# A change to a kernel

A Trainium2 kernel in Tile for eight cores. Each change is traced through the code before it is run; then its result is given, and at the end why.

## The inputs

From the reference program:

~~~python
D_MODEL = 1024
BATCH = 1
SEQ = 128
DEPTH = 1
DEC_BATCH = 1
DEC_SEQ = 1024
PAST_LEN = 128
GRID_W = 64
N_HEADS = 16
HEAD_DIM = 64
D_RWKV = N_HEADS * HEAD_DIM
D_CONV = D_MODEL
CONV_W = 3
D_DECAY_LORA = 64
D_AAA_LORA = 64
D_GATE_LORA = 128
D_FF = 4 * D_MODEL
N_BRANCH = 2
D_IN_PROJ = 3 * D_RWKV + 2 * D_DECAY_LORA + 2 * D_AAA_LORA + D_GATE_LORA + 3 * D_CONV + N_BRANCH * D_MODEL
EPS = 1e-6
LNX_EPS = 64e-5
kernel_name = 'bidir_rwkv7_shortconv_flow_step'
_drawn_inputs = setup_float32
def setup_float32(seed: int = 0) -> dict:
    key = jax.random.key(0)
    ks = jax.random.split(key, 32)
    def nrm(i, shape, scale):
        return scale * jax.random.normal(ks[i], shape, dtype=jnp.float32)
    st_shape = (DEC_BATCH, DEPTH, N_HEADS, HEAD_DIM, HEAD_DIM)
    return {
        'x_prompt': nrm(0, (BATCH, SEQ, D_MODEL), 1.0),
        'x_sample': nrm(1, (DEC_BATCH, DEC_SEQ, D_MODEL), 1.0),
        'state_rwkv_fwd': nrm(2, st_shape, 0.5),
        'state_rwkv_bwd': nrm(3, st_shape, 0.5),
        'c': nrm(4, (DEC_BATCH, D_MODEL), 1.0),
        'c_ctx': nrm(5, (D_MODEL,), 1.0),
        'norm1_g': 1.0 + nrm(6, (DEPTH, D_MODEL), 0.05),
        'norm2_g': 1.0 + nrm(7, (DEPTH, D_MODEL), 0.05),
        'w_ada': nrm(8, (DEPTH, D_MODEL, 6 * D_MODEL), 0.5 * D_MODEL ** -0.5),
        'b_ada': nrm(9, (DEPTH, 6 * D_MODEL), 0.02),
        'w_in': nrm(10, (DEPTH, D_MODEL, D_IN_PROJ), D_MODEL ** -0.5),
        'w0': -1.0 + nrm(11, (DEPTH, 2, D_RWKV), 0.3),
        'w2': nrm(12, (DEPTH, 2, D_DECAY_LORA, D_RWKV), 0.1),
        'a0': nrm(13, (DEPTH, 2, D_RWKV), 0.1),
        'a2': nrm(14, (DEPTH, 2, D_AAA_LORA, D_RWKV), 0.5 * D_AAA_LORA ** -0.5),
        'g2': nrm(15, (DEPTH, D_GATE_LORA, D_RWKV), D_GATE_LORA ** -0.5),
        'k_k': 0.85 + nrm(16, (DEPTH, D_RWKV), 0.05),
        'k_a': 1.0 + nrm(17, (DEPTH, D_RWKV), 0.05),
        'r_k': nrm(18, (DEPTH, N_HEADS, HEAD_DIM), 0.1),
        'lnx_w': 1.0 + nrm(19, (DEPTH, D_RWKV), 0.05),
        'lnx_b': nrm(20, (DEPTH, D_RWKV), 0.02),
        'conv_w': nrm(21, (DEPTH, CONV_W, D_CONV), CONV_W ** -0.5),
        'w_pa': nrm(22, (DEPTH, D_RWKV, D_MODEL), D_RWKV ** -0.5),
        'w_pb': nrm(23, (DEPTH, D_CONV, D_MODEL), D_CONV ** -0.5),
        'w_o': nrm(24, (DEPTH, D_MODEL, D_MODEL), D_MODEL ** -0.5),
        'w_ff1': nrm(25, (DEPTH, D_MODEL, D_FF), D_MODEL ** -0.5),
        'w_ff2': nrm(26, (DEPTH, D_FF, D_MODEL), D_FF ** -0.5),
        'final_norm_g': 1.0 + nrm(27, (D_MODEL,), 0.05),
    }
def setup_float32(seed=0):
    import zlib
    import numpy as np
    out = dict(_drawn_inputs(seed))
    spreads = {}
    factors = {'state_rwkv_fwd': 8.0,
     'state_rwkv_bwd': 8.0,
     'k_k': 22.925,
     'lnx_w': 8.0,
     'lnx_b': 42.744,
     'norm2_g': 3.048}
    for name, (base, spread) in spreads.items():
        noise = np.random.default_rng([zlib.crc32(name.encode()), seed]).standard_normal(out[name].shape)
        drawn = base * np.exp(spread * noise) if base else spread * noise
        out[name] = __import__('jax').numpy.asarray(drawn.astype(out[name].dtype))
    for name, factor in factors.items():
        out[name] = (out[name] * factor).astype(out[name].dtype)
    return out
def setup_inputs():
    return {k: jnp.asarray(v).astype(jnp.bfloat16) for k, v in setup_float32(0).items()}
~~~

## The kernel

This version passes the check below. Parts that the changes do not touch are left out, as marked.

~~~python
import math
from contextlib import ExitStack
import ml_dtypes
import numpy as np
from concourse import bass, mybir
from concourse.kernels.custom_comms.mesh import (
    tile_mesh_allgather_device,
    tile_mesh_alltoall_device,
)
BF = mybir.dt.bfloat16
F32 = mybir.dt.float32
AF = mybir.ActivationFunctionType
ALU = mybir.AluOpType
GROUPS = [list(range(8))]
AXES = ("core_a", "core_b", "hbm")
C0 = 0.5 * math.exp(-0.5)
LEVELS = (2, 4, 8, 16, 32)
def input_shard_spec():
    return {
        "x_prompt": (None, AXES, None),
        "x_sample": (None, AXES, None),
        "state_rwkv_fwd": (None, None, AXES, None, None),
# ... lines 23 to 29 left out
        "g2": (None, None, AXES),
        "k_k": (None, AXES),
        "k_a": (None, AXES),
        "r_k": (None, AXES, None),
# ... lines 34 to 40 left out
    parts, where, at = [], {}, 0
    def put(name, a):
        nonlocal at
        if a.shape[0] == 64:
            a = np.concatenate([a, a], 0)
        parts.append(a.astype(np.float32))
        where[name] = (at, a.shape[1])
        at += a.shape[1]
# ... lines 49 to 65 left out
def kernel(tc, ins, outs):
    nc = tc.nc
    sync, act, dve, pool, pe = nc.sync, nc.scalar, nc.vector, nc.gpsimd, nc.tensor
    es = ExitStack()
    with es:
        main = es.enter_context(tc.sbuf_pool(name="main", bufs=1))
        class Region:
            def __init__(self, lo, hi):
                self.at, self.hi = lo, hi
            def tile(self, shape, dt, name):
                n = int(np.prod(shape[1:])) * (4 if dt == F32 else 2)
                n = (n + 31) // 32 * 32
                t = main.tile(shape, dt, name=name, tag=name, offset=self.at)
                self.at += n
                assert self.at <= self.hi, (name, self.at, self.hi)
                return t
        A0, B0, C0_, P0, END = 0, 65536, 65536 + 49152, 65536 + 49152 + 65536, 212800
        sb = Region(P0, END)
# ... lines 84 to 88 left out
        def zps(shape, dt=F32):
            return pz.tile(shape, dt, tag="z", name="zps")
        def wps(shape, dt=F32):
            return pw.tile(shape, dt, tag="w", name="wps")
        def cps(shape, dt=F32):
            return pc.tile(shape, dt, tag="c", name="cps")
        pid = sync.partition_id()
        cnp, cw = _constants()
        cdram = nc.inline_tensor(cnp, name="consts")
        cst = sb.tile([128, cnp.shape[1]], BF, name="cst")
        def K(name):
            a, n = cw[name]
            return cst[:, a : a + n]
        vrow = [sb.tile([n, 128], BF, name=f"vrow{i}") for i, n in enumerate((22, 36))]
        vec = sb.tile([128, 72], F32, name="vec")
        eps6 = sb.tile([128, 1], F32, name="eps6")
        epsl = sb.tile([128, 1], F32, name="epsl")
        xT = sb.tile([128, 8, 144], BF, name="xT")
        modall = sb.tile([128, 48, 2], F32, name="modall")
        fng = sb.tile([128, 8], F32, name="fng")
        wada = se.tile([128, 8, 768], BF, name="wada")
        xs = se.tile([128, 1024], BF, name="xs")
        xp = se.tile([16, 1024], BF, name="xp")
        junk2 = se.tile([16, 1024], BF, name="junk2")
        wlo = se.tile([128, 8, 384], BF, name="wlo")
        xall = sx.tile([128, 8, 8, 144], BF, name="xall")
        xhT = se.tile([128, 8, 144], BF, name="xhT")
        xno = se.tile([128, 8, 144], BF, name="xno")
        wz = [(sx if g < 7 else sb).tile([128, 8, 128], BF, name=f"wz{g}") for g in range(8)]
        ET_ = mybir.EngineType
        start = ExitStack()
        start.enter_context(tc.manual_schedule(engines={ET_.SP, ET_.PE, ET_.DVE, ET_.Activation}))
        zero = se.tile([128, 512], BF, name="zero")
        dve.memset(zero[:], 0.0)
        for _ in range(10):
            pwarm = zps([128, 512])
            pe.matmul(pwarm[:], lhsT=zero[:, 0:128], rhs=zero[:], start=True, stop=True)
        dve.memset(eps6[:], 1e-6)
        dve.memset(epsl[:], 64e-5)
        ln_exp = "natural_log_exp_and_others"
        first = act.preload_act_table_set(ln_exp)
        sync.dma_start(out=cst[:, 0:128], in_=cdram[:, 0:128])
        sync.dma_start(out=xs[:], in_=ins["x_sample"][0])
        act.dma_start(out=xp[:], in_=ins["x_prompt"][0])
        w_in3 = ins["w_in"][0].rearrange("(a p) m -> p a m", p=128)
        rows = {}
        at = [0, 0]
        def vload(eng, half, name, ap, n):
            eng.dma_start(out=vrow[half][at[half] : at[half] + n, :], in_=ap)
            rows[name] = 32 * half + at[half]
            at[half] += n
        def by128(ap):
            return ap.rearrange("(a b) -> a b", b=128)
        w2s = sb.tile([128, 128], BF, name="w2s")
        a2s = sb.tile([128, 128], BF, name="a2s")
        g2s = sb.tile([128, 128], BF, name="g2s")
        stl = sb.tile([128, 2, 64], BF, name="stl")
        vload(sync, 0, "c", by128(ins["c"][0]), 8)
        vload(pool, 0, "cx", by128(ins["c_ctx"][:]), 8)
        vload(act, 0, "b_ada", by128(ins["b_ada"][0]), 6)
        sync.dma_start(out=wlo[:], in_=w_in3[:, :, 3072:3456])
        wa = ins["w_ada"][0].rearrange("(a p) m -> p a m", p=128)
        for h in range(2):
            sync.dma_start(out=wada[:, :, 384 * h : 384 * h + 384], in_=wa[:, :, 384 * h : 384 * h + 384])
        vload(act, 1, "g1", by128(ins["norm1_g"][0]), 8)
        vload(act, 1, "g2n", by128(ins["norm2_g"][0]), 8)
        vload(act, 1, "fng", by128(ins["final_norm_g"][:]), 8)
        vload(pool, 1, "w0", ins["w0"][0], 2)
        vload(pool, 1, "a0", ins["a0"][0], 2)
        vload(pool, 1, "k_k", ins["k_k"][:, :], 1)
        vload(pool, 1, "k_a", ins["k_a"][:, :], 1)
        vload(sync, 1, "r_k", ins["r_k"][:].rearrange("o h k -> o (h k)"), 1)
        vload(sync, 1, "lw", ins["lnx_w"][:, :], 1)
        vload(sync, 1, "lb", ins["lnx_b"][:, :], 1)
        vload(sync, 1, "cw", ins["conv_w"][0], 3)
        def V(name, i=0, n=1):
            return vec[:, rows[name] + i : rows[name] + i + n]
        ident = K("ident")
        def vec_in(half):
            n = (22, 36)[half]
            pv = zps([128, 64], BF)
            pe.transpose(pv[:, 0:n], vrow[half][:, :], ident[0:n, 0:n])
            dve.tensor_copy(vec[:, 32 * half : 32 * half + n], pv[:, 0:n])
        vec_in(0)
        cth = sb.tile([128, 16], F32, name="cth")
        dve.tensor_scalar(out=cth[:], in0=vec[:, 0:16], scalar1=-1.0, scalar2=80.0, op0=ALU.mult, op1=ALU.min)
        with tc.issue_after(first.ins):
            act.activation(cth[:], cth[:], AF.Exp)
        dve.tensor_scalar(out=cth[:], in0=cth[:], scalar1=1.0, scalar2=None, op0=ALU.add)
        dve.reciprocal(cth[:], cth[:])
        sc = sb.tile([128, 8, 2], BF, name="sc")
        dve.tensor_tensor(
            out=sc[:].rearrange("p k c -> p c k"),
            in0=cth[:].rearrange("p (c k) -> p c k", c=2),
            in1=vec[:, 0:16].rearrange("p (c k) -> p c k", c=2),
            op=ALU.mult,
        )
        ss = sb.tile([128, 2], F32, name="ss")
        junk = se.tile([128, 1024], BF, name="junk")
        dve.memset(ss[:], 1.0)
        act.activation(junk[:], xs[:], AF.Square, accum_out=ss[:, 0:1])
        dve.scalar_tensor_tensor(out=junk2[:], in0=xp[:], scalar=1.0, in1=xp[:], op0=ALU.mult, op1=ALU.mult, accum_out=ss[0:16, 1:2])
        rs = sb.tile([128, 2], F32, name="rs")
        act.activation(rs[:], ss[:], AF.Ln, bias=eps6[:], scale=1.0 / 1024)
        act.activation(rs[:], rs[:], AF.Exp, scale=-0.5)
        act.preload_act_table_set("exp_and_others")
        xsn = se.tile([128, 1024], BF, name="xsn")
        xpn = se.tile([16, 1024], BF, name="xpn")
        dve.tensor_scalar(out=xsn[:], in0=xs[:], scalar1=rs[:, 0:1], scalar2=None, op0=ALU.mult)
        dve.tensor_scalar(out=xpn[:], in0=xp[:], scalar1=rs[0:16, 1:2], scalar2=None, op0=ALU.mult)
        def xpose(dst, a, b):
            for k0 in (0, 4):
                pt = wps([128, 4, 256], BF)
                for k in range(4):
                    kt = k0 + k
                    pe.transpose(pt[:, k, 0:128], a[:, kt * 128 : kt * 128 + 128], ident)
                    pe.transpose(pt[:, k, 128:144], b[:, kt * 128 : kt * 128 + 128], ident[0:16, 0:16])
                if k0:
                    act.activation(dst[:, k0 : k0 + 4, :], pt[:, :, 0:144], AF.Copy)
                else:
                    dve.tensor_copy(dst[:, k0 : k0 + 4, :], pt[:, :, 0:144])
        xpose(xhT, xsn, xpn)
        pm = zps([128, 6, 2])
        for t in range(6):
            for kt in range(8):
                pe.matmul(pm[:, t, :], lhsT=wada[:, kt, t * 128 : t * 128 + 128], rhs=sc[:, kt, :], start=kt == 0, stop=kt == 7)
        mown = sb.tile([128, 6, 2], F32, name="mown")
        dve.tensor_tensor(out=mown[:], in0=pm[:], in1=V("b_ada", 0, 6).unsqueeze(2).to_broadcast([128, 6, 2]), op=ALU.add)
        with tc.collective(replica_groups=GROUPS, shared_outs=[xall[:], modall[:]], sems=3) as cc:
            r0, r1, r2 = cc.sems
            def send(sem, k0):
                return cc.remote_dma_broadcast_einops(xall[:, :, k0 : k0 + 4, :], xhT[:, k0 : k0 + 4, :], remote_sem=sem, repeat="R p k t -> S p R k t")
            i0 = send(r0, 0)
            im = cc.remote_dma_broadcast_einops(
                modall[:].rearrange("p (r t) c -> p r (t c)", r=8), mown[:].rearrange("p t c -> p (t c)"), remote_sem=r1, repeat="R p f -> S p R f"
            )
            i2 = send(r2, 4)
            cc.wait_inc(r0, i0, acquire=[xall[:, :, 0:4, :]])
            cc.wait_inc(r1, im, acquire=[modall[:]])
            cc.wait_inc(r2, i2, acquire=[xall[:, :, 4:8, :]])
        zbase = [0, 1024, 2048, 4480, 5504, 3456, 6528, 7552]
        def wzload(g):
            sync.dma_start(out=wz[g][:], in_=w_in3[:, :, bass.ds(pid * 128 + zbase[g], 128)])
        vec_in(1)
        dve.tensor_copy(wz[1][:, 0, 0:2], modall[:, 0, :])
        wzload(1)
        sync.dma_start(out=w2s[:], in_=ins["w2"][0].rearrange("d l m -> (d l) m"))
        sync.dma_start(out=a2s[:], in_=ins["a2"][0].rearrange("d l m -> (d l) m"))
        wzload(0)
        sync.dma_start(out=cst[:, 128:], in_=cdram[:, 128:])
        wzload(2)
        sync.dma_start(out=g2s[:], in_=ins["g2"][0])
        sync.dma_start(out=stl[:, 0, :], in_=ins["state_rwkv_fwd"][0, 0].rearrange("h v k -> (h v) k"))
        sync.dma_start(out=stl[:, 1, :], in_=ins["state_rwkv_bwd"][0, 0].rearrange("h v k -> (h v) k"))
        start.close()
        order_sp = ExitStack()
        order_sp.enter_context(tc.manual_schedule(engines={ET_.SP}))
        sh1, sc1, gt1, sh2, sc2, gt2 = [modall[:, 8 * j : 8 * j + 8, :] for j in range(6)]
        m1 = sb.tile([128, 8, 2], F32, name="m1")
        m2 = sb.tile([128, 8, 2], F32, name="m2")
        g1h = sb.tile([128, 8, 2], F32, name="g1h")
        dve.scalar_tensor_tensor(out=m1[:], in0=sc1, scalar=1.0, in1=V("g1", 0, 8).unsqueeze(2).to_broadcast([128, 8, 2]), op0=ALU.add, op1=ALU.mult)
        tok = [slice(0, 128), slice(128, 144)]
        def modulate(eng, out, in_, kt, s):
            if eng is act:
                act.activation(out, in_, AF.Identity, scale=m1[:, kt, s : s + 1], bias=sh1[:, kt, s : s + 1])
            else:
                eng.tensor_scalar(out=out, in0=in_, scalar1=m1[:, kt, s : s + 1], scalar2=sh1[:, kt, s : s + 1], op0=ALU.mult, op1=ALU.add)
        def mod_all(kts, r0, r1, engs):
            for kt, eng in zip(kts, engs):
                v = xall[:, r0:r1, kt, tok[0]]
                modulate(eng, v, v, kt, 0)
        def mod_prompt(kts, engs):
            for kt, eng in zip(kts, engs):
                v = xall[:, :, kt, tok[1]]
                modulate(eng, v, v, kt, 1)
        for kt in range(8):
            for s in range(2):
                modulate(act if s == 0 and kt % 2 else dve, xno[:, kt, tok[s]], xhT[:, kt, tok[s]], kt, s)
        dve.scalar_tensor_tensor(out=m2[:], in0=sc2, scalar=1.0, in1=V("g2n", 0, 8).unsqueeze(2).to_broadcast([128, 8, 2]), op0=ALU.add, op1=ALU.mult)
        dve.tensor_scalar(out=g1h[:], in0=gt1, scalar1=0.5, scalar2=None, op0=ALU.mult)
        lo = sb.tile([128, 3, 144], BF, name="lo")
        lo_at = sb.at
        loall = sb.tile([128, 8, 3, 144], BF, name="loall")
        def low_rank():
            pl = wps([128, 3, 144])
            for j in range(3):
                for kt in range(8):
                    pe.matmul(pl[:, j, :], lhsT=wlo[:, kt, j * 128 : j * 128 + 128], rhs=xno[:, kt, :], start=kt == 0, stop=kt == 7)
            act.activation(lo[:, 0, :], pl[:, 0, :], AF.Tanh)
            act.activation(lo[:, 2, :], pl[:, 2, :], AF.Tanh, scale=0.5)
            dve.tensor_copy(lo[:, 1, :], pl[:, 1, :])
            dve.tensor_scalar(out=lo[:, 2, :], in0=lo[:, 2, :], scalar1=0.5, scalar2=0.5, op0=ALU.mult, op1=ALU.add)
            tile_mesh_allgather_device(
                tc,
                loall[:].rearrange("p r j t -> p r (j t)"),
                lo[:].rearrange("p j t -> p (j t)"),
                "R p f -> S p R f",
                replica_groups=GROUPS,
            )
            dve.tensor_copy(wz[3][:, 0, 0:1], lo[:, 2, 0:1])
            for g in (3, 6, 7, 4, 5):
                wzload(g)
            sync.dma_start(out=wpb[:], in_=w3("w_pb"))
        r_base = Region(A0, A0 + 9216)
        r_conv = Region(A0, A0 + 9216)
        r_kk = Region(A0 + 9216, A0 + 18432)
        r_kk2 = Region(A0 + 9216, A0 + 18432)
        r_bk = Region(A0 + 18432, A0 + 23040)
        r_bk1 = Region(A0 + 23040, A0 + 27808)
        r_th1 = Region(A0 + 23040, A0 + 27808)
        r_ln = Region(A0 + 9216, A0 + 24576)
        r_prep = Region(A0 + 27808, A0 + 51264)
        r_hi = Region(A0 + 51264, B0)
        r_lo = Region(lo_at, lo_at + 6912)
        sm = Region(C0_, P0)
        rT = r_base.tile([128, 1152], BF, name="rT")
        kT = r_base.tile([128, 1152], BF, name="kT")
        kkn = r_base.tile([128, 1152], BF, name="kkn")
        vT = r_base.tile([128, 1152], BF, name="vT")
        upad = r_conv.tile([128, 16, 66], BF, name="upad")
        ppad = r_conv.tile([128, 130], BF, name="ppad")
        cvo = r_conv.tile([128, 1152], BF, name="cvo")
        kk0 = r_kk.tile([128, 1152], BF, name="kk0")
        kks = r_kk.tile([128, 1152], BF, name="kks")
        lnt = r_kk.tile([128, 1152], F32, name="lnt")
        At = r_kk2.tile([128, 36, 64], BF, name="At")
        Kc = [r_kk2.tile([128, 18, 64], BF, name=f"Kc{d}") for d in range(2)]
        Bc, kd = [None, None], [None, None]
        for d, r in ((0, r_bk), (1, r_bk1)):
            Bc[d] = r.tile([128, 18, 64], BF, name=f"Bc{d}")
            kd[d] = r.tile([128, 1152], BF, name=f"kd{d}")
        th1 = [r_prep.tile([128, 18, 66], F32, name="th10"), r_th1.tile([128, 18, 66], F32, name="th11")]
        tha = [r_prep.tile([128, 1152], BF, name=f"tha{d}") for d in range(2)]
        cs = r_prep.tile([128, 18, 66], F32, name="cs")
        ET = r_prep.tile([128, 18, 66], BF, name="ET")
        EN = r_prep.tile([128, 18, 64], BF, name="EN")
        ag = r_prep.tile([128, 1152], BF, name="ag")
        bch = r_prep.tile([128, 1152], BF, name="bch")
        smk = r_hi.tile([128, 18, 66], BF, name="smk")
        cgs = r_hi.tile([128, 8, 3, 144], BF, name="cgs")
        kds_at = r_hi.at
        kds = r_hi.tile([128, 1152], BF, name="kds")
        gout = r_hi.tile([128, 1152], BF, name="gout")
        ccz = sb.tile([128, 1152], BF, name="ccz")
        cgr_at = sb.at
        cgr = sb.tile([128, 8, 3, 144], BF, name="cgr")
        xa_at = sb.at
        xa = sb.tile([128, 8, 144], BF, name="xa")
        xar = sb.tile([128, 8, 144], BF, name="xar")
        Pm = Region(B0 + 18432, B0 + 18432 + 6144).tile([128, 36, 64], BF, name="Pm")
        AR = [sm.tile([128, 18, 2, 64], BF, name=f"AR{d}") for d in range(2)]
        AMall = sm.tile([128, 4, 36, 64], BF, name="AM")
        AM = [AMall[:, j, :, :] for j in range(4)]
        BK = sm.tile([128, 2, 36, 64], BF, name="BK")
        Vt = sm.tile([128, 18, 64], BF, name="Vt")
        AkV = sm.tile([128, 36, 64], BF, name="AkV")
        Gt = sm.tile([128, 36, 64], BF, name="Gt")
        Xm = sm.tile([128, 36, 64], BF, name="Xm")
        Zm = sm.tile([128, 36, 64], BF, name="Zm")
        bon = sm.tile([128, 1152], BF, name="bon")
        PC = sm.tile([128, 36], F32, name="PC")
        sst = sm.tile([128, 20, 2, 64], BF, name="sst")
        Hm, Nm, MT, RG = Xm, AkV, AM[0], AM[2]
        def quad(h):
            return slice(64 * h, 64 * h + 64)
        def ch(t):
            return t[:].rearrange("p (c t) -> p c t", t=64)
        def zpieces(g, evac):
            def piece(r0, n):
                ps = zps([128, 2, 144])
                for kt in range(8):
                    pe.matmul(ps[:], lhsT=wz[g][:, kt, :], rhs=xall[:, r0 : r0 + n, kt, :], start=kt == 0, stop=kt == 7)
                evac(r0, n, ps)
            return [lambda r0=r0: piece(r0, 2) for r0 in (0, 2, 4, 6)]
        def sview(t, r0, n):
            a = r0 * 128 + (128 if r0 >= 4 else 0)
            return t[:, a : a + n * 128].rearrange("p (r t) -> p r t", r=n)
        def pview(t, r0, n):
            return t[:, 512 + r0 * 16 : 512 + (r0 + n) * 16].rearrange("p (r t) -> p r t", r=n)
        def ev_copy(dst):
            def ev(r0, n, ps):
                act.activation(sview(dst, r0, n), ps[:, 0:n, 0:128], AF.Copy)
                act.activation(pview(dst, r0, n), ps[:, 0:n, 128:144], AF.Copy)
            return ev
        tanhs = []
        def ev_copy_dve(dst):
            def ev(r0, n, ps):
                dve.tensor_copy(sview(dst, r0, n), ps[:, 0:n, 0:128])
                dve.tensor_copy(pview(dst, r0, n), ps[:, 0:n, 128:144])
            return ev
        def ev_gate(j):
            def ev(r0, n, ps):
                tanhs.append(act.activation(cgs[:, r0 : r0 + n, j, :], ps[:, 0:n, :], AF.Tanh, scale=0.5))
            return ev
        def ev_u(r0, n, ps):
            dve.tensor_tensor(out=sview(ccz, r0, n), in0=ps[:, 0:n, 0:128], in1=sview(ccz, r0, n), op=ALU.mult)
            dve.tensor_tensor(out=pview(ccz, r0, n), in0=ps[:, 0:n, 128:144], in1=pview(ccz, r0, n), op=ALU.mult)
        def ev_cb(r0, n, ps):
            dve.tensor_tensor(out=cgs[:, r0 : r0 + n, 0, 0:128], in0=ps[:, 0:n, 0:128], in1=sview(cvo, r0, n), op=ALU.mult)
            dve.tensor_tensor(out=cgs[:, r0 : r0 + n, 0, 128:144], in0=ps[:, 0:n, 128:144], in1=pview(cvo, r0, n), op=ALU.mult)
        halves = ((0, 0), (8, 640))
        def rows8(t, col):
            return t[:, col : col + 512].rearrange("p (c t) -> p c t", t=64)
        def conv_in():
            for c, col in halves:
                pool.tensor_copy(upad[:, c : c + 8, 1:65], rows8(ccz, col))
            pool.tensor_copy(ppad[:, 1:129], ccz[:, 512:640])
        def conv_tap(j):
            if j == 1:
                dve.tensor_scalar(out=cvo[:], in0=ccz[:], scalar1=V("cw", 1), scalar2=None, op0=ALU.mult)
                return
            for c, col in halves:
                dve.tensor_scalar(out=rows8(kds, col), in0=upad[:, c : c + 8, j : j + 64], scalar1=V("cw", j), scalar2=None, op0=ALU.mult)
            dve.tensor_scalar(out=kds[:, 512:640], in0=ppad[:, j : j + 128], scalar1=V("cw", j), scalar2=None, op0=ALU.mult)
            dve.tensor_tensor(out=cvo[:], in0=cvo[:], in1=kds[:], op=ALU.add)
        def w3(name):
            return ins[name][0].rearrange("(a p) m -> p a m", p=128)
        wpb = Region(C0_ - 16384, C0_).tile([128, 8, 1024], BF, name="wpb")
        wpa = Region(B0, B0 + 16384).tile([128, 8, 1024], BF, name="wpa")
        wo = Region(B0 + 16384, B0 + 32768).tile([128, 8, 1024], BF, name="wo")
        wf1 = [Region(A0 + 8192 * kt, B0).tile([128, 4096], BF, name=f"wf1_{kt}") for kt in range(8)]
        wf2 = [Region(C0_ + 8192 * i, P0).tile([128, 4, 1024], BF, name=f"wf2_{i}") for i in range(8)]
        def mm1152(lhsT, rhs_sample, rhs_prompt):
            for i in range(2):
                a = wps([128, 512])
                pe.matmul(a[:], lhsT=lhsT, rhs=rhs_sample(i), start=True, stop=True)
                yield a, slice(640 * i, 640 * i + 512)
            b = wps([128, 128])
            pe.matmul(b[:], lhsT=lhsT, rhs=rhs_prompt, start=True, stop=True)
            yield b, slice(512, 640)
        def mmflat(lhsT, t):
            return mm1152(lhsT, lambda i: t[:, 640 * i : 640 * i + 512], t[:, 512:640])
        def lora_mm(wt, d, j):
            rows_ = slice(64 * d, 64 * d + 64)
            return mm1152(
                wt[rows_, :],
                lambda i: loall[rows_, 4 * i : 4 * i + 4, j, 0:128],
                loall[rows_, :, j, 128:144],
            )
        hw0 = sb.tile([128, 4], F32, name="hw0")
        dve.tensor_scalar(out=hw0[:, 0:2], in0=V("w0", 0, 2), scalar1=0.5, scalar2=None, op0=ALU.mult)
        dve.tensor_scalar(out=hw0[:, 2:4], in0=V("a0", 0, 2), scalar1=0.5, scalar2=None, op0=ALU.mult)
        kah = sb.tile([128, 2], F32, name="kah")
        dve.tensor_scalar(out=kah[:, 0:1], in0=V("k_a"), scalar1=0.5, scalar2=None, op0=ALU.mult)
        dve.tensor_scalar(out=kah[:, 1:2], in0=V("k_a"), scalar1=-0.5, scalar2=1.0, op0=ALU.mult, op1=ALU.add)
        pool.memset(smk[:], 1.0)
        pool.memset(smk[:, :, 0:1], 0.0)
        pool.memset(smk[:, :, 65:66], 0.0)
        pool.memset(Pm[:], 0.0)
        def lora_act(d):
            for p, s in lora_mm(w2s, d, 0):
                act.activation(th1[d][:, s.start // 64 : s.stop // 64, 1:65], p[:].rearrange("p (c t) -> p c t", t=64), AF.Tanh, bias=hw0[:, d : d + 1], scale=0.5)
            for p, s in lora_mm(a2s, d, 1):
                last = act.activation(tha[d][:, s], p[:], AF.Tanh, bias=hw0[:, 2 + d : 3 + d], scale=0.5)
            return last
        def prep_a(d):
            t = th1[d]
            dve.tensor_scalar(out=t[:, :, 1:65], in0=t[:, :, 1:65], scalar1=1.0, scalar2=None, op0=ALU.add)
            f = lambda t: t[:].rearrange("p c t -> p (c t)")[:, :: (1 if d == 0 else -1)]
            dve.tensor_tensor_scan(out=f(cs), data0=f(smk), data1=f(t), initial=0.0, op0=ALU.mult, op1=ALU.add)
            act.activation(ET[:], cs[:], AF.Exp, scale=-C0)
            act.activation(EN[:], cs[:, :, 1:65], AF.Exp, scale=C0)
            for u0, u1, s0 in halfspan[d]:
                act.activation(PC[:, u0:u1], cs[:, s0 : s0 + u1 - u0, 64 if d == 0 else 1], AF.Exp, scale=-C0)
        def prep_b(d):
            dve.tensor_scalar(out=ag[:], in0=tha[d][:], scalar1=kah[:, 0:1], scalar2=kah[:, 1:2], op0=ALU.mult, op1=ALU.add)
            dve.tensor_tensor(out=kd[d][:], in0=kT[:], in1=ag[:], op=ALU.mult)
            dve.tensor_scalar(out=ag[:], in0=tha[d][:], scalar1=0.5, scalar2=0.5, op0=ALU.mult, op1=ALU.add)
        def prep_c(d):
            o = 2 * d
            dve.tensor_tensor(out=bch[:], in0=kkn[:], in1=ag[:], op=ALU.mult)
            dve.tensor_tensor(out=AR[d][:, :, 0, :], in0=ch(kkn), in1=ET[:, :, o : o + 64], op=ALU.mult)
            dve.tensor_tensor(out=Bc[d][:], in0=ch(bch), in1=EN[:], op=ALU.mult)
            dve.tensor_tensor(out=AR[d][:, :, 1, :], in0=ch(rT), in1=ET[:, :, 1:65], op=ALU.mult)
            dve.tensor_tensor(out=Kc[d][:], in0=ch(kd[d]), in1=EN[:], op=ALU.mult)
# ... lines 465 to 474 left out
        def slot(c):
            return c if c < 8 else c + 2 if c < 16 else c - 8
        def uc(d, c):
            return uof[(d, slot(c))]
        def pairmm(p, q_lhsT, q_rhs, start=True, stop=True):
            for h in range(2):
                q = quad(h)
                pe.matmul(p(q), lhsT=q_lhsT(q), rhs=q_rhs(q), start=start, stop=stop)
# ... lines 483 to 495 left out
        def am(u0, u1, part):
            return [lambda u=u: st_AM(u, min(4, u1 - u), part) for u in range(u0, u1, 4)]
# ... lines 498 to 513 left out
        def st_Z0(a, b):
            d = unit[a][0]
            n = b - a
            dve.tensor_tensor(out=Zm[:, a:b, :], in0=AM[0][:, a:b, :], in1=K(f"l0t{d}").unsqueeze(1).to_broadcast([128, n, 64]), op=ALU.mult)
            dve.tensor_tensor(out=Zm[:, a:b, :], in0=Zm[:, a:b, :], in1=K("eye2").unsqueeze(1).to_broadcast([128, n, 64]), op=ALU.add)
        def st_X0(u0, u1):
            n = u1 - u0
            p = wps([128, 5, 64], BF)
            for i in range(n):
                for h in range(2):
                    q = quad(h)
                    pe.transpose(p[q, i, :], Zm[q, u0 + i, :], ident[q, q])
            act.activation(Xm[:, u0:u1, :], p[:, 0:n, :], AF.Copy)
        def half(t, m, e):
            return t.rearrange("p u (b e m) -> p u b e m", e=2, m=m)[:, :, :, e, :]
        def half1(t, m, e):
            return t.rearrange("p (b e m) -> p b e m", e=2, m=m)[:, :, e, :]
        def blocks(t, m):
            return t.rearrange("p u (b m) -> p u b m", m=m)
# ... lines 533 to 566 left out
        def st_AkV(u0, u1):
            n = u1 - u0
            p = wps([128, 5, 64])
            for i in range(n):
                u = u0 + i
                pairmm(lambda q: p[q, i, :], lambda q: AM[2][q, u, :], lambda q: Vt[q, unit[u][1], :])
            act.activation(AkV[:, u0:u1, :], p[:, 0:n, :], AF.Copy)
        def st_GH(u0, u1):
            n = u1 - u0
            p = wps([128, 5, 64])
            for i in range(n):
                u = u0 + i
                pairmm(lambda q: p[q, i, :], lambda q: Zm[q, u, :], lambda q: At[q, u, :])
            act.activation(Gt[:, u0:u1, :], p[:, 0:n, :], AF.Copy, scale=-1.0)
            p2 = wps([128, 5, 64])
            for i in range(n):
                u = u0 + i
                pairmm(lambda q: p2[q, i, :], lambda q: Zm[q, u, :], lambda q: AkV[q, u, :])
            act.activation(Hm[:, u0:u1, :], p2[:, 0:n, :], AF.Copy)
        def st_MN(u0, u1):
            n = u1 - u0
            p = wps([128, 5, 64])
            for i in range(n):
                u = u0 + i
                pairmm(lambda q: p[q, i, :], lambda q: Gt[q, u, :], lambda q: BK[q, 0, u, :])
            dve.tensor_tensor(out=MT[:, u0:u1, :], in0=p[:, 0:n, :], in1=K("eye2").unsqueeze(1).to_broadcast([128, n, 64]), op=ALU.add)
            p2 = wps([128, 5, 64])
            for i in range(n):
                u = u0 + i
# ... lines 596 to 598 left out
        def st_RG(u0, u1):
            n = u1 - u0
            d, s0 = unit[u0]
            p = wps([128, 5, 64])
            pairmm(lambda q: p[q, 0:n, :], lambda q: ident[q, q], lambda q: AR[d][q, s0 : s0 + n, 1, :], True, False)
            for i in range(n):
                u = u0 + i
                pairmm(lambda q: p[q, i, :], lambda q: Gt[q, u, :], lambda q: AM[1][q, u, :], False, i == n - 1)
            act.activation(RG[:, u0:u1, :], p[:, 0:n, :], AF.Copy)
        def bonus_in():
            dve.tensor_tensor(out=kds[:], in0=kd[0][:], in1=kd[1][:], op=ALU.add)
            dve.tensor_tensor(out=kds[:], in0=kds[:], in1=rT[:], op=ALU.mult)
            dve.tensor_scalar(out=kds[:], in0=kds[:], scalar1=V("r_k"), scalar2=None, op0=ALU.mult)
        def bonus():
            for p, s in mmflat(K("blk"), kds):
                dve.tensor_tensor(out=bon[:, s], in0=p[:], in1=vT[:, s], op=ALU.mult)
        def do_gout():
            for p, s in mm1152(g2s[:], lambda i: loall[:, 4 * i : 4 * i + 4, 2, 0:128], loall[:, :, 2, 128:144]):
                act.activation(gout[:, s], p[:], AF.Copy)
        def vtm():
            for c0 in (0, 10):
                p = wps([128, 8, 64])
                for c in range(c0, c0 + 8):
                    pairmm(lambda q: p[q, c - c0, :], lambda q: ch(vT)[q, c, :], lambda q: K("proj")[q, q])
                act.activation(Vt[:, c0 : c0 + 8, :], p[:], AF.Copy)
            p = wps([128, 2, 64], BF)
            for c in (8, 9):
                for h in range(2):
                    q = quad(h)
                    pe.transpose(p[q, c - 8, :], ch(vT)[q, c, :], ident[q, q])
            dve.tensor_copy(Vt[:, 8:10, :], p[:])
        def chain(d, c, s_in, s_out):
            u = uc(d, c)
            p = cps([128, 64])
            pairmm(lambda q: p[q, :], lambda q: MT[q, u, :], lambda q: s_in[q, :])
            dve.scalar_tensor_tensor(out=s_out, in0=p[:], scalar=PC[:, u : u + 1], in1=Nm[:, u, :], op0=ALU.mult, op1=ALU.add)
        def state_in(d, c):
            if c < 16:
                return sst[:, c if d == 0 else 15 - c, d, :]
            first = 16 + d
            return None if c == first else Nm[:, uc(d, first), :]
        def run_y(tag, chunks, views, gviews):
            n = len(chunks)
            w = n * 64
            p = wps([128, 8, 64])
            for i, c in enumerate(chunks):
                mms = []
# ... lines 646 to 657 left out
            ysq = r_ln.tile([128, w], BF, name=f"ysq{tag}")
            yc = r_ln.tile([128, w], BF, name=f"yc{tag}")
            lrs = r_ln.tile([128, w], F32, name=f"lrs{tag}")
            py = p[:, 0:n, :].rearrange("p c t -> p (c t)")
            if not centred:
                wkv = r_ln.tile([128, w], BF, name=f"wkv{tag}")
                act.activation(wkv[:], py, AF.Copy)
                yield
                pj = wps([128, 512])
                pe.matmul(pj[:, 0:w], lhsT=K("proj"), rhs=wkv[:], start=True, stop=True)
                py = pj[:, 0:w]
            act.activation(ysq[:], py, AF.Square)
            yield
            pv_ = wps([128, 512])
            pe.matmul(pv_[:, 0:w], lhsT=K("blk"), rhs=ysq[:], start=True, stop=True)
            with tc.issue_after(third.ins):
                act.activation(lrs[:], pv_[:, 0:w], AF.Ln, bias=epsl[:], scale=1.0 / 64)
            act.activation(lrs[:], lrs[:], AF.Exp, scale=-0.5)
            yield
            eng = dve if centred else pool
            dve.tensor_tensor(out=yc[:], in0=py, in1=lrs[:], op=ALU.mult)
            eng.tensor_scalar(out=yc[:], in0=yc[:], scalar1=V("lw"), scalar2=V("lb"), op0=ALU.mult, op1=ALU.add)
            y3 = yc[:].rearrange("p (a t) -> p a t", a=len(views))
            for a, (sl, o) in enumerate(zip(views, gviews)):
                eng.tensor_tensor(out=y3[:, a, :], in0=y3[:, a, :], in1=bon[:, sl], op=ALU.add)
                k = o.shape[1]
                eng.tensor_tensor(
# ... lines 685 to 690 left out
        def new_states():
            pst = cps([128, 2, 64], BF)
            for d in range(2):
                for h in range(2):
                    q = quad(h)
                    pe.transpose(pst[q, d, :], sst[q, 19, d, :], ident[q, q])
            r_so = Region(kds_at, kds_at + 2304)
            so = r_so.tile([128, 2, 64], BF, name="so")
            dve.tensor_copy(so[:], pst[:])
            sog = r_so.tile([128, 8, 2, 64], BF, name="sog")
            tile_mesh_allgather_device(
                tc, sog[:].rearrange("p r d k -> p r (d k)"), so[:].rearrange("p d k -> p (d k)"), "R p f -> S p R f", replica_groups=GROUPS
            )
            return sog
        def states_out(sog):
            for d in range(2):
                sync.dma_start(out=outs[2 + d][0, 0].rearrange("(r h) v k -> (h v) r k", r=8), in_=sog[:, :, d, :])
        mT = r_lo.tile([128, 8, 144], BF, name="mT")
        tb = r_lo.tile([128, 8, 144], BF, name="tb")
        def pb_steps():
            for j0, n in ((0, 3), (3, 3), (6, 2)):
                ps = zps([128, 3, 144])
                for j in range(j0, j0 + n):
                    for kt in range(8):
                        pe.matmul(ps[:, j - j0, :], lhsT=wpb[:, kt, j * 128 : j * 128 + 128], rhs=cgr[:, kt, 0, :], start=kt == 0, stop=kt == 7)
                        if kt % 2:
                            yield
                dve.scalar_tensor_tensor(out=tb[:, j0 : j0 + n, :], in0=cgr[:, j0 : j0 + n, 2, :], scalar=1.0, in1=ps[:, 0:n, :], op0=ALU.add, op1=ALU.mult)
        def run(pieces):
            for p in pieces:
                p()
        with tc.manual_schedule(engines={mybir.EngineType.PE}):
            lo4, hi4 = (0, 1, 2, 3), (4, 5, 6, 7)
            mod_all(lo4, 0, 8, (dve, dve, dve, act))
            mod_prompt(lo4, (dve, dve, dve, dve))
            mod_all(hi4, 0, 4, (dve, dve, dve, act))
            mod_prompt(hi4, (dve, act, dve, act))
            low_rank()
            mod_all(hi4, 4, 8, (dve, dve, dve, act))
            for d in range(2):
                pool.memset(th1[d][:, :, 0:1], 0.0)
                pool.memset(th1[d][:, :, 65:66], 0.0)
            run(zpieces(1, ev_copy(kT)))
            xpose(xT, xs, xp)
            zr = zpieces(0, ev_copy_dve(rT))
            lora_act(0)
            zr.pop(0)()
            dve.tensor_scalar(out=kk0[:], in0=kT[:], scalar1=V("k_k"), scalar2=None, op0=ALU.mult)
            act.activation(kks[:], kT[:], AF.Square, scale=V("k_k"))
            lo_tanh = lora_act(1)
            prep_a(0)
            zr.pop(0)()
            with tc.issue_after(lo_tanh.ins):
                second = act.preload_act_table_set(ln_exp)
            for p, s in mmflat(K("blk"), kks):
                with tc.issue_after(second.ins):
                    act.activation(lnt[:, s], p[:], AF.Ln)
            act.activation(lnt[:], lnt[:], AF.Exp, scale=-0.5)
            dve.scalar_tensor_tensor(out=kkn[:], in0=lnt[:], scalar=1e6, in1=kk0[:], op0=ALU.min, op1=ALU.mult)
            prep_b(0)
            run(zr)
            run(zpieces(2, ev_copy(vT)))
            prep_c(0)
            zc = zpieces(3, ev_copy(ccz)) + zpieces(6, ev_gate(1))
            zc.pop(0)()
            vtm()
            run(am(0, 10, 0))
            prep_a(1)
            run(am(0, 10, 1))
            prep_b(1)
# ... lines 761 to 777 left out
            def levels(groups, fill):
                for m in LEVELS:
                    for g in groups:
                        st_P(*g, m)
                    if fill:
                        run(fill.pop(0))
                    for g in groups:
                        st_XZ(*g, m)
                    if fill:
                        run(fill.pop(0))
                for f in fill:
                    run(f)
            def of(f, *groups):
                return [lambda g=g: f(*g) for g in groups]
            pool.memset(upad[:], 0.0)
            pool.memset(ppad[:], 0.0)
            zg = zpieces(7, ev_gate(2)) + zpieces(4, ev_u)
            run(of(st_X0, *early[2:]))
# ... lines 796 to 809 left out
            )
            with tc.issue_after(tanhs[-1].ins):
                third = act.preload_act_table_set(ln_exp)
            more = zpieces(5, ev_cb)
            p0 = cps([128, 2, 64])
# ... lines 815 to 817 left out
            def step(i):
                for d in range(2):
                    chain(d, i if d == 0 else 15 - i, sst[:, i, d, :], sst[:, i + 1, d, :])
            def prompt_step():
                for d in range(2):
                    chain(d, 17 - d, Nm[:, uc(d, 16 + d), :], sst[:, 19, d, :])
            def steps(*ii):
                return [lambda i=i: step(i) for i in ii]
            f1 = ins["w_ff1"][0].rearrange("(a p) m -> p a m", p=128)
            def f1load(kt):
                sync.dma_start(out=wf1[kt][:], in_=f1[:, kt, :])
            def f2load(i):
                sync.dma_start(out=wf2[i][:], in_=w3("w_ff2")[:, 4 * i : 4 * i + 4, :])
            def gates_out():
                tile_mesh_alltoall_device(
                    tc, cgr[:].rearrange("p r j t -> p r (j t)"), cgs[:].rearrange("p r j t -> p r (j t)"), replica_groups=GROUPS
                )
                pool.tensor_copy(wpa[:, 0, 0:1], cgr[:, 0, 0, 0:1])
                sync.dma_start(out=wpa[:], in_=w3("w_pa"))
                f1load(0)
            for kt in (3, 4, 5):
# ... lines 839 to 855 left out
            run(of(st_GH, *later[0:2]) + of(st_MN, *later[0:2]) + steps(7) + of(st_GH, *later[2:4]) + steps(8) + of(st_MN, *later[2:4]))
            sync.dma_start(out=wo[:], in_=w3("w_o"))
            states_out(sogs[0])
            pb = pb_steps()
            pend = []
            def advance():
                for g_ in list(pend):
                    try:
                        next(g_)
                    except StopIteration:
                        pend.remove(g_)
            def chunk_out(r0, r1):
                return xa[:, r0:r1, 0:128]
            pend.append(run_y("p", [16, 17], [slice(512, 640)], [xa[:, :, 128:144]]))
            for i in range(9, 15):
# ... lines 871 to 901 left out
        sh2b = sb.tile([128, 8, 2], BF, name="sh2b")
# ... lines 903 to 906 left out
        def proj(w, rhs, nk, ncol, ev):
            for j0 in range(0, ncol, 3):
                n = min(3, ncol - j0)
                ps = zps([128, 3, 144])
                for j in range(n):
                    for kt in range(nk):
                        pe.matmul(ps[:, j, :], lhsT=w(kt)[:, (j0 + j) * 128 : (j0 + j) * 128 + 128], rhs=rhs(kt), start=kt == 0, stop=kt == nk - 1)
                ev(j0, n, ps[:, 0:n, :])
        def ev_a(j0, n, ps):
            dve.scalar_tensor_tensor(out=mT[:, j0 : j0 + n, :], in0=cgr[:, j0 : j0 + n, 1, :], scalar=1.0, in1=ps, op0=ALU.add, op1=ALU.mult)
            dve.tensor_tensor(out=mT[:, j0 : j0 + n, :], in0=mT[:, j0 : j0 + n, :], in1=tb[:, j0 : j0 + n, :], op=ALU.add)
        proj(lambda kt: wpa[:, kt, :], lambda kt: xar[:, kt, :], 8, 8, ev_a)
        x1 = r_cg.tile([128, 8, 144], F32, name="x1")
        sq = r_sq.tile([128, 8, 144], BF, name="sq")
        def resid(dst, base, gate, then):
            def ev(j0, n, ps):
                for j in range(n):
                    for s in range(2):
                        dve.scalar_tensor_tensor(out=dst[:, j0 + j, tok[s]], in0=ps[:, j, tok[s]], scalar=gate[:, j0 + j, s : s + 1], in1=base[:, j0 + j, tok[s]], op0=ALU.mult, op1=ALU.add)
                act.activation(sq[:, j0 : j0 + n, :], dst[:, j0 : j0 + n, :], AF.Square)
                then(j0, n)
            return ev
        def rownorm(dst):
            ps = zps([128, 144])
            for kt in range(8):
                pe.matmul(ps[:], lhsT=K("ones"), rhs=sq[:, kt, :], start=kt == 0, stop=kt == 7)
            act.activation(dst[:], ps[:], AF.Ln, bias=eps6[:], scale=1.0 / 1024)
            act.activation(dst[:], dst[:], AF.Exp, scale=-0.5)
        y1 = r_cg.tile([128, 8, 144], BF, name="y1")
        def scaled(j0, n):
            for j in range(j0, j0 + n):
                act.activation(y1[:, j, tok[0]], x1[:, j, tok[0]], AF.Copy, scale=m2[:, j, 0:1])
                pool.tensor_scalar(out=y1[:, j, tok[1]], in0=x1[:, j, tok[1]], scalar1=m2[:, j, 1:2], scalar2=None, op0=ALU.mult)
        proj(lambda kt: wo[:, kt, :], lambda kt: mT[:, kt, :], 8, 8, resid(x1, xT, g1h, scaled))
        rs2 = r_xa.tile([128, 144], F32, name="rs2")
        rownorm(rs2)
        xn2 = r_lo.tile([128, 8, 144], BF, name="xn2")
        for k0 in (0, 4):
# ... lines 945 to 949 left out
        hT = r_pb.tile([128, 32, 144], BF, name="hT")
        def ev_f1(j0, n, ps):
            act.activation(hT[:, j0 : j0 + n, :], ps, AF.Relu)
            dve.tensor_tensor(out=hT[:, j0 : j0 + n, :], in0=hT[:, j0 : j0 + n, :], in1=hT[:, j0 : j0 + n, :], op=ALU.mult)
        proj(lambda kt: wf1[kt], lambda kt: xn2[:, kt, :], 8, 32, ev_f1)
        x2 = r_pa.tile([128, 8, 144], F32, name="x2")
        yT = r_pa.tile([128, 8, 144], BF, name="yT")
        ys = r_pa.tile([128, 1024], BF, name="ys")
        r_out = Region(A0, B0)
        ysg = r_out.tile([128, 8, 1024], BF, name="ysg")
        yo = r_out.tile([128, 8, 1024], BF, name="yo")
        ypg = r_out.tile([128, 8, 8, 16], BF, name="ypg")
        ypk = r_out.tile([128, 8, 8, 16], BF, name="ypk")
        yps = r_out.tile([128, 1024], BF, name="yps")
        yp = r_out.tile([128, 8, 16], BF, name="yp")
        rsg = r_out.tile([128, 8], F32, name="rsg")
        rsc = r_out.tile([128, 1], F32, name="rsc")
        rsp = r_out.tile([128, 16], F32, name="rsp")
        with tc.collective(replica_groups=GROUPS, shared_outs=[ysg[:], ypg[:], rsg[:]], sems=3) as cc:
            s_y, s_p, s_r = cc.sems
            sent = []
            def piece_out(j0, n):
                for j in range(j0, j0 + n):
                    act.activation(yT[:, j, :], x2[:, j, :], AF.Copy, scale=V("fng", j))
                po = wps([128, 4, 128], BF)
                for j in range(n):
                    pe.transpose(po[:, j, :], yT[:, j0 + j, 0:128], ident)
                cols = slice(128 * j0, 128 * (j0 + n))
                dve.tensor_copy(ys[:, cols], po[:, 0:n, :].rearrange("p k t -> p (k t)"))
                sent.append(cc.remote_dma_broadcast_einops(ysg[:, :, cols], ys[:, cols], remote_sem=s_y, repeat="R p f -> S p R f"))
# ... lines 980 to 993 left out
            )
            cc.wait_inc(s_y, sum(sent), acquire=[ysg[:]])
            cc.wait_inc(s_r, i_r, acquire=[rsg[:]])
            cc.wait_inc(s_p, i_p, acquire=[ypg[:]])
        for r in range(8):
            sc_ = rsg[:, r : r + 1]
# ... lines 1000 to 1006 left out
        for kt in range(8):
# ... lines 1008 to 1011 left out
~~~

## The check

Each version is built for the chip and then run in the instruction-level simulator with its race detector on. The run must end, and the outputs must be finite and agree with the reference within bounds. A version can fail by a data race, a semaphore race, a deadlock, NaN or inf, wrong values, a read of memory that it has not written, or a refusal by the build. The simulator fills memory that was never written with NaN and refuses most reads of bytes that still belong to an earlier tile. Tile gives a tile its slot at its first write; tiles of one tag take their slots in the order in which the code first writes them, while other ready work may be reordered; a deadlock over slots is found when the kernel is built.

## Change 1, to the kernel above

~~~diff
--- before.py
+++ after.py
@@ -123,6 +123,8 @@
         for _ in range(10):
             pwarm = zps([128, 512])
             pe.matmul(pwarm[:], lhsT=zero[:, 0:128], rhs=zero[:], start=True, stop=True)
+        ss = sb.tile([128, 2], F32, name="ss")
+        dve.memset(ss[:], 1.0)
         dve.memset(eps6[:], 1e-6)
         dve.memset(epsl[:], 64e-5)
         ln_exp = "natural_log_exp_and_others"
@@ -146,10 +148,10 @@
         vload(sync, 0, "c", by128(ins["c"][0]), 8)
         vload(pool, 0, "cx", by128(ins["c_ctx"][:]), 8)
         vload(act, 0, "b_ada", by128(ins["b_ada"][0]), 6)
-        sync.dma_start(out=wlo[:], in_=w_in3[:, :, 3072:3456])
         wa = ins["w_ada"][0].rearrange("(a p) m -> p a m", p=128)
         for h in range(2):
             sync.dma_start(out=wada[:, :, 384 * h : 384 * h + 384], in_=wa[:, :, 384 * h : 384 * h + 384])
+        sync.dma_start(out=wlo[:], in_=w_in3[:, :, 3072:3456])
         vload(act, 1, "g1", by128(ins["norm1_g"][0]), 8)
         vload(act, 1, "g2n", by128(ins["norm2_g"][0]), 8)
         vload(act, 1, "fng", by128(ins["final_norm_g"][:]), 8)
@@ -183,9 +185,7 @@
             in1=vec[:, 0:16].rearrange("p (c k) -> p c k", c=2),
             op=ALU.mult,
         )
-        ss = sb.tile([128, 2], F32, name="ss")
         junk = se.tile([128, 1024], BF, name="junk")
-        dve.memset(ss[:], 1.0)
         act.activation(junk[:], xs[:], AF.Square, accum_out=ss[:, 0:1])
         dve.scalar_tensor_tensor(out=junk2[:], in0=xp[:], scalar=1.0, in1=xp[:], op0=ALU.mult, op1=ALU.mult, accum_out=ss[0:16, 1:2])
         rs = sb.tile([128, 2], F32, name="rs")
@@ -214,22 +214,25 @@
                 pe.matmul(pm[:, t, :], lhsT=wada[:, kt, t * 128 : t * 128 + 128], rhs=sc[:, kt, :], start=kt == 0, stop=kt == 7)
         mown = sb.tile([128, 6, 2], F32, name="mown")
         dve.tensor_tensor(out=mown[:], in0=pm[:], in1=V("b_ada", 0, 6).unsqueeze(2).to_broadcast([128, 6, 2]), op=ALU.add)
-        with tc.collective(replica_groups=GROUPS, shared_outs=[xall[:], modall[:]], sems=3) as cc:
-            r0, r1, r2 = cc.sems
-            def send(sem, k0):
-                return cc.remote_dma_broadcast_einops(xall[:, :, k0 : k0 + 4, :], xhT[:, k0 : k0 + 4, :], remote_sem=sem, repeat="R p k t -> S p R k t")
-            i0 = send(r0, 0)
+        with tc.collective(replica_groups=GROUPS, shared_outs=[xall[:], modall[:]], sems=5) as cc:
+            sems = cc.sems
+            def send(i):
+                return cc.remote_dma_broadcast_einops(
+                    xall[:, :, 2 * i : 2 * i + 2, :], xhT[:, 2 * i : 2 * i + 2, :], remote_sem=sems[i], repeat="R p k t -> S p R k t"
+                )
+            i0 = send(0)
             im = cc.remote_dma_broadcast_einops(
-                modall[:].rearrange("p (r t) c -> p r (t c)", r=8), mown[:].rearrange("p t c -> p (t c)"), remote_sem=r1, repeat="R p f -> S p R f"
+                modall[:].rearrange("p (r t) c -> p r (t c)", r=8), mown[:].rearrange("p t c -> p (t c)"), remote_sem=sems[4], repeat="R p f -> S p R f"
             )
-            i2 = send(r2, 4)
-            cc.wait_inc(r0, i0, acquire=[xall[:, :, 0:4, :]])
-            cc.wait_inc(r1, im, acquire=[modall[:]])
-            cc.wait_inc(r2, i2, acquire=[xall[:, :, 4:8, :]])
+            inc = [i0] + [send(i) for i in (1, 2, 3)]
+            cc.wait_inc(sems[4], im, acquire=[modall[:]])
+            for i in range(4):
+                cc.wait_inc(sems[i], inc[i], acquire=[xall[:, :, 2 * i : 2 * i + 2, :]])
         zbase = [0, 1024, 2048, 4480, 5504, 3456, 6528, 7552]
         def wzload(g):
             sync.dma_start(out=wz[g][:], in_=w_in3[:, :, bass.ds(pid * 128 + zbase[g], 128)])
         vec_in(1)
+        xpose(xT, xs, xp)
         dve.tensor_copy(wz[1][:, 0, 0:2], modall[:, 0, :])
         wzload(1)
         sync.dma_start(out=w2s[:], in_=ins["w2"][0].rearrange("d l m -> (d l) m"))
@@ -271,14 +274,14 @@
         lo_at = sb.at
         loall = sb.tile([128, 8, 3, 144], BF, name="loall")
         def low_rank():
-            pl = wps([128, 3, 144])
-            for j in range(3):
+            pl = wps([128, 2, 144])
+            pl1 = wps([128, 144])
+            for j, o in ((0, pl[:, 0, :]), (1, pl1[:]), (2, pl[:, 1, :])):
                 for kt in range(8):
-                    pe.matmul(pl[:, j, :], lhsT=wlo[:, kt, j * 128 : j * 128 + 128], rhs=xno[:, kt, :], start=kt == 0, stop=kt == 7)
+                    pe.matmul(o, lhsT=wlo[:, kt, j * 128 : j * 128 + 128], rhs=xno[:, kt, :], start=kt == 0, stop=kt == 7)
             act.activation(lo[:, 0, :], pl[:, 0, :], AF.Tanh)
-            act.activation(lo[:, 2, :], pl[:, 2, :], AF.Tanh, scale=0.5)
-            dve.tensor_copy(lo[:, 1, :], pl[:, 1, :])
-            dve.tensor_scalar(out=lo[:, 2, :], in0=lo[:, 2, :], scalar1=0.5, scalar2=0.5, op0=ALU.mult, op1=ALU.add)
+            last = act.activation(lo[:, 2, :], pl[:, 1, :], AF.Tanh, scale=0.5)
+            dve.tensor_copy(lo[:, 1, :], pl1[:])
             tile_mesh_allgather_device(
                 tc,
                 loall[:].rearrange("p r j t -> p r (j t)"),
@@ -286,10 +289,12 @@
                 "R p f -> S p R f",
                 replica_groups=GROUPS,
             )
-            dve.tensor_copy(wz[3][:, 0, 0:1], lo[:, 2, 0:1])
+            pool.tensor_copy(wz[3][:, 0, 0:1], loall[:, 0, 2, 0:1])
+            pool.tensor_scalar(out=loall[:, :, 2, :], in0=loall[:, :, 2, :], scalar1=0.5, scalar2=0.5, op0=ALU.mult, op1=ALU.add)
             for g in (3, 6, 7, 4, 5):
                 wzload(g)
             sync.dma_start(out=wpb[:], in_=w3("w_pb"))
+            return last
         r_base = Region(A0, A0 + 9216)
         r_conv = Region(A0, A0 + 9216)
         r_kk = Region(A0 + 9216, A0 + 18432)
@@ -723,29 +728,28 @@
             lo4, hi4 = (0, 1, 2, 3), (4, 5, 6, 7)
             mod_all(lo4, 0, 8, (dve, dve, dve, act))
             mod_prompt(lo4, (dve, dve, dve, dve))
+            lo_tanh = low_rank()
+            with tc.issue_after(lo_tanh.ins):
+                second = act.preload_act_table_set(ln_exp)
             mod_all(hi4, 0, 4, (dve, dve, dve, act))
-            mod_prompt(hi4, (dve, act, dve, act))
-            low_rank()
+            mod_prompt(hi4, (dve, dve, dve, act))
             mod_all(hi4, 4, 8, (dve, dve, dve, act))
             for d in range(2):
                 pool.memset(th1[d][:, :, 0:1], 0.0)
                 pool.memset(th1[d][:, :, 65:66], 0.0)
             run(zpieces(1, ev_copy(kT)))
-            xpose(xT, xs, xp)
+            dve.tensor_scalar(out=kk0[:], in0=kT[:], scalar1=V("k_k"), scalar2=None, op0=ALU.mult)
+            dve.tensor_tensor(out=kks[:], in0=kk0[:], in1=kk0[:], op=ALU.mult)
             zr = zpieces(0, ev_copy_dve(rT))
-            lora_act(0)
             zr.pop(0)()
-            dve.tensor_scalar(out=kk0[:], in0=kT[:], scalar1=V("k_k"), scalar2=None, op0=ALU.mult)
-            act.activation(kks[:], kT[:], AF.Square, scale=V("k_k"))
-            lo_tanh = lora_act(1)
-            prep_a(0)
-            zr.pop(0)()
-            with tc.issue_after(lo_tanh.ins):
-                second = act.preload_act_table_set(ln_exp)
             for p, s in mmflat(K("blk"), kks):
                 with tc.issue_after(second.ins):
                     act.activation(lnt[:, s], p[:], AF.Ln)
             act.activation(lnt[:], lnt[:], AF.Exp, scale=-0.5)
+            lora_act(0)
+            zr.pop(0)()
+            prep_a(0)
+            lora_act(1)
             dve.scalar_tensor_tensor(out=kkn[:], in0=lnt[:], scalar=1e6, in1=kk0[:], op0=ALU.min, op1=ALU.mult)
             prep_b(0)
             run(zr)
~~~

### Trace

1. The hunks in diff order.
 - `ss` and its `dve.memset(ss[:], 1.0)` move up to follow the warm-up matmuls. The tile stays in `sb`, 8 bytes padded to 32.
 - The `wlo` load moves behind the two `wada` loads on SP.
 - The first collective goes from 3 to 5 semaphores. `xhT` goes out in four pieces of two k-tiles, with `modall` on `sems[4]`.
 - `xpose(xT, xs, xp)` moves into the start block, after `vec_in(1)`.
 - `low_rank` splits its PSUM tile into `pl` [128,2,144] and `pl1` [128,144], both tag "w". The gate's 0.5x+0.5 moves from `lo` to `loall`, on Pool. The write into `wz[3]` becomes a Pool copy from `loall`. The last Tanh is returned.
 - In the main block, `low_rank` and the `second` table load come earlier. `kks` becomes a DVE product of `kk0`. The Ln/Exp work precedes `lora_act(0)`, and `lora_act(1)` follows `prep_a(0)`.

2. `ss`. The memset writes both columns. The readers and writers `accum_out=ss[:, 0:1]`, `ss[0:16, 1:2]` and the Ln all come later under the same name. Rows 16..127 of column 1 keep 1.0. Tiles from `w2s` to `stl`, `cth` and `sc` shift by 32 bytes. The `sb` total is unchanged, and `lo_at` is taken after all of them, so it has its old value.

3. `wlo` order. `wlo` is first read in `low_rank`, and `wada` by the `pm` matmuls. Each reader depends on its own load, so only time changes.

4. The collective. Trips of `send(i)`: i=0 moves k-tiles 0..1 on `sems[0]`, i=1 moves 2..3, and i=3 moves 6..7 on `sems[3]`. The list is `inc = [i0] + [send(i) for i in (1, 2, 3)]`, so `inc[i]` matches `sems[i]`, and `im` matches `sems[4]`.
 Could one increment satisfy another wait? Each semaphore takes one broadcast and has one `wait_inc` with that broadcast's amount, so none is shared. The acquire slices 0:2, 2:4, 4:6 and 6:8 cover all eight k-tiles of `xall`, and `modall` is acquired whole. Waiting on `sems[4]` first blocks nothing, because every send precedes every wait in the code. Source and destination slices both have k=2, t=144, which fits the repeat pattern.

5. Early `xpose` of `xs`, `xp`. PE, DVE and ACT follow code order here. `xpose` needs the first load of `cst`, `xs` and `xp`, all issued above. Each `pt` is 4*256*2 = 2048 bytes, one bank. DVE evacuates the first and ACT the second.
 Could the in-order queues close a cycle through the collective? `xpose` reads nothing received, and the DVE copy from `modall` stands after it. The sends need `xhT` and `mown`, produced earlier. No edge leads back from `xpose` to a send. `xT` has its own bytes in `sb`, and its reader is the `resid` base, far later.

6. `low_rank` banks. `pl` is 2*144*4 = 1152 bytes and `pl1` 576; each gets its own bank. Two live "w" tiles need two slots. In `run_y`, `pj` is still read through `py` when `pv_` is already written, so the pool has at least two.
 Matmul order: j=0 into `pl[:,0]`, 8 trips; j=1 into `pl1`; j=2 into `pl[:,1]`. Does the start of j=2 harm j=0? The Trainium skill's PSUM page says `first_mm` clears bits over the bank and not data. Group j=0 has already ended, so its values stay. ACT reads `pl[:, 0, :]` and `pl[:, 1, :]`, DVE reads `pl1`; every column read was written, and Tile orders the reads behind the PE writes.

7. The gate. `lo[:, 2, :]` now holds tanh in bf16 and goes out so. After the allgather:
 `pool.tensor_copy(wz[3][:, 0, 0:1], loall[:, 0, 2, 0:1])`
 `pool.tensor_scalar(out=loall[:, :, 2, :], ...)`.
 Both operands are SBUF, legal for Pool, and the shape is [128,8,144] on both sides. Apart from the two Pool instructions, the only printed reader of slice j=2 is `do_gout`, which comes later, so a RAW edge orders it. The arithmetic is the old one, on the same bf16 tanh. `lora_mm` reads j=0 and 1, which Pool does not write.
 Can a late remote write hit the in-place update? The update depends on the whole allgather having arrived. The second Pool instruction overwrites bytes the first reads, and Tile orders that write behind the read.

8. `wz[3]` and SP. `wzload(3)` overwrites the dummy column and now waits for Pool, hence for every peer's `lo`. A peer's `lo` needs `wlo`, `xno` and the first collective, all issued ahead of that wait on SP. So a stalled SP does not hold back what it waits for. `wz[3]` is fully rewritten before `zpieces(3)`.

9. Overlaid memory. `kT`, `kk0`, `kks`, `lnt` and `th1` use explicit offsets in A0; the offsets of `se` lie in omitted lines. By order alone: the readers of `xs`, `xp` (`xpose`), of `wlo`, `xno` (`low_rank`) and of `xhT` (sends, modulate) all stand before the first writes of `kT`, `kks`, `lnt` and the `th1` memsets. The move of both functions is to an earlier place, so no old reader is left behind a new owner.

10. `kk0` and `kks`. `kT` is written by all four pieces of `zpieces(1)`, then `kk0` from `kT`, then `kks = kk0*kk0`. DVE reads two SBUF inputs at the same start partition, which is legal. The squared rows now carry the bf16 rounding of `kk0`, the same numbers that `kkn` multiplies, so the normalisation differs only by rounding. `lnt` is filled over 0:512, 640:1152 and 512:640 before the in-place Exp.

11. Tables. `second` now loads `natural_log_exp_and_others` after `lo_tanh`, and Tanh in `lora_act` comes after it.
 Would Tanh evaluate under the wrong set? The Trainium skill's ScalarE page warns that a missing function yields wrong values silently, and says a back-end pass puts a load before each activation that needs one. The later Tanh in `ev_gate` also stands after `second`. This costs a switch, not a value. The Ln copies keep their edge to `second`, and no cycle arises, since `second` depends only on `lo_tanh`.

12. PE order in the main block: `low_rank`, `zpieces(1)`, one piece of `zr`, `blk` matmuls, `lora_act(0)`, a piece, `lora_act(1)`, the rest. A "w" slot from `mmflat` is freed by an Ln that needs only `second`; those from `lora_act` by a Tanh that needs `loall` and `hw0`. None waits for a later matmul. `prep_a(0)` reads `th1[0]`, filled by `lora_act(0)` and the edge memsets before it. `prep_b(0)` reads `tha[0]`, `kT`; `prep_a(1)` stands well after `lora_act(1)`. The `mod_prompt` change only moves one k-tile from ACT to DVE.

13. Weighing. No printed line gives a missing order, an unwritten read or an illegal operand. The riskiest new access is Pool's in-place rewrite of `loall[:, :, 2, :]`; it is closed by its place after the allgather and before `do_gout`. The remaining doubt lies in the Tanh calls behind the moved table load and in the omitted offsets of `se`. The forecast is that the version passes.

Verdict before the run: it passes the check (chance of passing: 86 in 100).

### Result

The version passed the check.

## Why change 1 passed

A near version deadlocked:

~~~text
concourse.bass_interp.DeadlockException: Deadlock detected!
Tile Pm_365 (needed by I-406, InstMemset from kernel.py::442) is waiting for a slot of tag 'Pm' (without tag= or offset=, a tile's tag is its name) of pool 'main' (bufs=1); live tiles on the bytes of that tag's free slots: wz0_125, wz2_127.
Tile kks_339 (needed by I-524, InstTensorTensor from kernel.py::741) is waiting for a slot of tag 'kks' (without tag= or offset=, a tile's tag is its name) of pool 'main' (bufs=1); live tiles on the bytes of that tag's free slots: xs_118.
[cut]
~~~

From that version to this one:

~~~diff
--- before.py
+++ after.py
@@ -233,4 +233,5 @@
             sync.dma_start(out=wz[g][:], in_=w_in3[:, :, bass.ds(pid * 128 + zbase[g], 128)])
         vec_in(1)
+        xpose(xT, xs, xp)
         dve.tensor_copy(wz[1][:, 0, 0:2], modall[:, 0, :])
         wzload(1)
@@ -746,5 +747,4 @@
                     act.activation(lnt[:, s], p[:], AF.Ln)
             act.activation(lnt[:], lnt[:], AF.Exp, scale=-0.5)
-            xpose(xT, xs, xp)
             lora_act(0)
             zr.pop(0)()
~~~

The weak point is the bytes that `kks` takes over from `xs`. `kks` is a fixed-offset tile, and the message for the near version says its slot's bytes were still held by `xs_118`. By the message's rule, `kks` cannot be written until the last reader of `xs` is done.

That reader is `xpose(xT, xs, xp)`. In the near version it stood after `act.activation(lnt[:], lnt[:], AF.Exp, scale=-0.5)`, inside the block with PE in manual order. The transposes were therefore behind the `mmflat(K("blk"), kks)` matmuls on PE. Those matmuls need `kks`; `kks` needs `xs` released; the release needs the transposes. The cycle follows from the code and the named pair.

Here `xpose` follows `vec_in(1)` in the start block, ahead of `kks` and its matmuls on PE. The kernel before the change was safe because `xpose` preceded `lora_act(0)`, hence `kks`.

The `Pm` line of the message is likely a consequence: `wz0` and `wz2` are still needed by `zpieces(0)` and `zpieces(2)`, whose remaining matmuls stand behind the blocked ones on PE. The build found the deadlock, so no program reached a chip.

The trace in hindsight. Step 9 decided it: the readers of `xs` and `xp` "stand before the first writes of `kT`, `kks`, `lnt`". It closes the real risk but does not draw the PE cycle that a later `xpose` would make, and step 13 ranks the `loall` rewrite above it.

Step 4 gives a false reason: "blocks nothing, because every send precedes every wait in the code". By default `cc.wait_inc` executes nothing and holds no engine; users of the acquired buffers wait. Its conclusion stands.

Step 12's "an Ln that needs only `second`" leaves something out: that Ln also writes `lnt`, a fixed-offset tile, so it needs the earlier owners of those bytes released too. The conclusion there, that nothing waits for a later matmul, holds because `xpose` comes first. Step 9 could not see the offsets of `se` and argued from order alone; step 7's "comes later" for `do_gout` rested on a call in left-out lines. The pass settles, in the simulator, the doubt about the `se` offsets; on a chip, not run.

To carry over. When a fixed-offset tile reuses another tile's bytes and PE is in manual order, check that the old tile's last PE reader stands ahead, on PE, of every matmul that needs the new tile.
